# A change to a kernel

A Trainium2 kernel in raw Bass. Each change is traced through the code before it is run; then its result is given, and at the end why.

## The inputs

From the reference program:

~~~python
D_MODEL = 1024
BATCH = 1
SEQ = 256
DEPTH = 1
HEAD_DIM = 64
N_HEADS_MOBA = 8
N_HEADS_SB = 8
D_MOBA = N_HEADS_MOBA * HEAD_DIM
D_SB = N_HEADS_SB * HEAD_DIM
MOBA_BLOCK = 256
MOBA_TOP_K = 3
Q_CHUNK = 128
ROPE_THETA = 500000.0
ROPE_DIM = HEAD_DIM // 4
D_FF = 2816
FFN_RES = 0.5
EPS = 1e-6
D_IN = 3 * D_MOBA + 3 * D_SB + 2 * D_MODEL
NEG = -1e30
DEPTH_2 = 2
CHUNK = 64
N_MEM = 256
A_GROUPS = 4
A_GROUP_DIM = 128
A_WIDTH = A_GROUPS * A_GROUP_DIM
A_BLOCK = 128
FOX_HEADS = 8
FOX_HEAD_DIM = 64
FOX_WIDTH = FOX_HEADS * FOX_HEAD_DIM
Q_BLOCK = 128
POOL_WINDOWS = (2, 4, 8, 16)
POOL_GROUP_DIM = 128
POOL_WIDTH = len(POOL_WINDOWS) * POOL_GROUP_DIM
CONV_WIDTH = 512
CONV_K = 3
MIX_WIDTH = 1024
EVEN_IN = 2 * A_WIDTH + 3 * FOX_WIDTH + FOX_HEADS
ODD_IN = POOL_WIDTH + 3 * CONV_WIDTH
XA_HEADS = 4
XA_HEAD_DIM = 128
XA_WIDTH = XA_HEADS * XA_HEAD_DIM
D_FF_2 = -(-(8 * D_MODEL) // (3 * 256)) * 256
N_EVEN = (DEPTH_2 + 1) // 2
N_ODD = DEPTH_2 // 2
def setup_inputs(seed=0):
    out = dict(first_inputs(seed))
    for name, value in second_inputs(seed + 1).items():
        if name != "x":
            out[name + "_2"] = value
    return out
def setup_inputs(seed=0):
    import zlib
    import numpy as np
    out = dict(_drawn_inputs(seed))
    spreads = {}
    factors = {'b_gate': 8.0,
     'g_xa_2': 8.0,
     'g_mem_2': 5.558,
     'xa_gq_2': 8.0,
     'xa_gk_2': 8.0,
     'e_g_qn_2': 5.912,
     'e_g_kn_2': 5.207,
     'o_s_pool_2': 2.95}
    for name, (base, spread) in spreads.items():
        noise = np.random.default_rng([zlib.crc32(name.encode()), seed]).standard_normal(out[name].shape)
        drawn = base * np.exp(spread * noise) if base else spread * noise
        out[name] = __import__('jax').numpy.asarray(drawn.astype(out[name].dtype))
    for name, factor in factors.items():
        out[name] = (out[name] * factor).astype(out[name].dtype)
    return out
~~~

## The kernel

This version passes the check below. Parts that the changes do not touch are left out, as marked.

~~~python
from contextlib import ExitStack
import numpy as np
import concourse.bass as bass
from concourse import mybir
from concourse.alu_op_type import AluOpType as ALU
F32 = mybir.dt.float32
F32R = mybir.dt.float32r
I32 = mybir.dt.int32
U16 = mybir.dt.uint16
ACT = mybir.ActivationFunctionType
AX = mybir.AxisListType
P = 128
T = 256
NT = T // P
D = 1024
KT = D // P
FF = 2816
FC = 256
NFC = FF // FC
# ... lines 20 to 31 left out
STREAM = [("ffn0", 66), ("w_in", 40), ("branch_sb", 4), ("branch_moba", 4), ("w_out", 8),
          ("ffn1", 66), ("mem_k0", 4), ("mem_v0", 4), ("e_in", 20), ("mem_k1", 4), ("mem_v1", 4), ("e_out", 8),
          ("xq0", 4), ("xo0", 4), ("ffn2", 66), ("o_in", 16), ("o_out", 8), ("xq1", 4), ("xo1", 4), ("ffn3", 66)]
FIRST = {}
TOTAL = 0
for _name, _count in STREAM:
    FIRST[_name] = TOTAL
# ... lines 39 to 98 left out
def two_block_kernel(nc, d, out):
    ctx = ExitStack()
    with ctx:
# ... lines 102 to 109 left out
        aTh = sb("aTh", [P, KT, T], F32R)
        aTl = sb("aTl", [P, KT, T], F32R)
        yTh = sb("yTh", [P, KT, T], F32R)
        yTl = sb("yTl", [P, KT, T], F32R)
        hTh = sb("hTh", [P, 2, T], F32R)
# ... lines 115 to 216 left out
        units_used = sem("units_used")
# ... lines 218 to 242 left out
        m0_high = sem("m0_high")
# ... lines 244 to 353 left out
        def _(sp):
# ... lines 355 to 358 left out
            def free_raw(u, c=0):
# ... lines 360 to 365 left out
                if u in Z_FREE:
                    sp.wait_ge(units_used, Z_FREE[u])
# ... lines 368 to 394 left out
            def load_ffn(f):
# ... lines 396 to 408 left out
                with sp.Fori(1, NFC - 2, 1) as c:
                    load_pass(c)
                for k in range(4):
                    load_down(u + 62 + k, f, 2 * (NFC - 2) + k)
# ... lines 413 to 480 left out
        def _(pool):
# ... lines 482 to 503 left out
            pool.wait_ge(units_used, 12)
# ... lines 505 to 528 left out
            for i in range(4):
                pool.wait_ge(units_used, 30 + 6 * i)
                pool.dma_start(gates[:, 0, 512 * i:512 * i + 512], bass.AP(bg.tensor, bg.offset + 512 * i, [[0, P], [1, 512]]))\
                    .then_inc(bias_in, 16)
            pool.wait_ge(units_used, 54)
            pool.dma_start(tri[:], d["c_tri"]).then_inc(consts_in, 16)
            pool.dma_start(causal[:], d["c_causal"]).then_inc(consts_in, 16)
            pool.wait_ge(units_used, 60)
# ... lines 537 to 548 left out
            for i in range(4):
                pool.wait_ge(units_used, FIRST["ffn1"] + 9 + 6 * i)
                pool.dma_start(memT[:, 2 * i:2 * i + 2, :], d["h_memT"][:, 2 * i:2 * i + 2, :]).then_inc(memt_in, 16)
                pool.wait_ge(units_used, FIRST["ffn1"] + 12 + 6 * i)
                pool.dma_start(mem_x[:, :, 256 * i:256 * i + 256], mv[:, :, 256 * i:256 * i + 256]).then_inc(mem_in, 16)
            for i in range(2):
                pool.wait_ge(units_used, FIRST["ffn1"] + 36 + 6 * i)
                pool.dma_start(final_gain[:, 512 * i:512 * i + 512], bass.AP(fn.tensor, fn.offset + 512 * i, [[0, P], [1, 512]]))\
                    .then_inc(fin_in, 16)
            pool.wait_ge(units_used, FIRST["ffn1"] + 48)
# ... lines 559 to 582 left out
        def _(act):
# ... lines 584 to 590 left out
            def split(u, c=0):
                u = u + LEAD
                if isinstance(c, int):
                    u, c = u + 6 * c, 0
                    if u >= TOTAL:
                        return
                act.wait_ge(loaded[SLOT[u]], 32 * NTH[u] + 32 * c)
                if u >= NSPLIT:
                    act.wait_ge(units_used, u - NSPLIT + 1 + 6 * c)
                copy(wh[:, u % NSPLIT, :], raws[SLOT[u]]).then_inc(high_done, 1)
            def splits(u, n):
                for i in range(n):
                    split(u + i)
            def xt_high_pair(norm, g):
                col = NORM_FILL[norm][1]
                act.wait_ge(xt_psum, 4 * (norm - 1) + g + 1)
                for j in range(2):
                    copy(aTh[:, 2 * g + j, :], bank[6 + g % 2][:, T * j:T * j + T],
                         vecs[:, col + 2 * g + j:col + 2 * g + j + 1]).then_inc(a_high, 1)
            def xt_high(norm, half):
                for g in (2 * half, 2 * half + 1):
                    xt_high_pair(norm, g)
            squares = [0]
            def junk_free():
                if squares[0]:
                    act.wait_ge(ssq_done, squares[0])
            def token_ssq(stat, src):
                for t in range(NT):
                    junk_free()
                    squares[0] += 1
                    act.activation(junk[:], src[:, t, :], ACT.Square,
                                   accum_out=ssq[:, 2 * stat + t:2 * stat + t + 1]).then_inc(ssq_done, 1)
            def rs(stat, t):
                return rstd[:, 2 * stat + t:2 * stat + t + 1]
            def rstd_known(stat):
                act.wait_ge(rstd_ready, RSTD_ORDER[stat] + 1)
            def load_tables(number):
                act.add_instruction(mybir.InstLoadActFuncSet(name=nc.get_next_instruction_name(), act_func_set_id=number))
            def km_split(l, n_normed):
                act.wait_ge(heads_normed, n_normed)
                halves = kz[l].rearrange("p t c -> p (t c)").bitcast(U16).rearrange("p (t c h) -> p h t c", t=NT, h=2)
                for h in range(2):
                    ins = copy(km_planes[l].rearrange("p (h t c) -> p h t c", h=2, t=NT)[:, h], halves[:, h])
                ins.then_inc(km_planed, 1)
                act.wait_ge(km_planed, l + 1)
            def km_turn(l):
                act.dma_start_transpose(km_planesT[l].rearrange("p (b r) -> p b r", r=P), km_planes[l]).then_inc(km_turned, 16)
            def km_join(l):
                act.wait_ge(km_turned, 16 * l + 16)
                turned = km_planesT[l].rearrange("p (h t k r) -> p h k t r", h=2, t=NT, k=4)
                halves = kTm[l].rearrange("p k t -> p (k t)").bitcast(U16).rearrange("p (k t r h) -> p h k t r", k=4, t=NT, h=2)
                for h in range(2):
                    ins = copy(halves[:, h], turned[:, h])
                ins.then_inc(km_joined, 1)
            def ffn(f, tail=None):
                u, norm = FIRST[f"ffn{f}"], FFN_NORM[f]
                def silu_step(c, first_bank=0):
                    for t in range(NT):
                        act.activation(silu[:, t, :], bank[first_bank + t][:, 0:FC], ACT.Silu, scale=rs(norm, t))\
                           .then_inc(silu_done, 1)
                def planes_step(c):
                    act.wait_ge(h_ready, 2 * NFC * f + 2 + 2 * c)
                    for h in range(2):
                        ins = copy(planes.rearrange("p (h t c) -> p h t c", h=2, t=NT)[:, h], hid_halves[:, h])
                    ins.then_inc(planes_done, 1)
                def turned_step(c, dst):
                    act.wait_ge(hT_joined, NFC * f + c + 1)
                    copy(dst, hT).then_inc(ht_high, 1)
                def turn_hidden():
                    act.dma_start_transpose(planesT.rearrange("p (b r) -> p b r", r=P), planes).then_inc(planes_turned, 16)
                def hidden(c, v, c6=0):
                    split(v, c6)
                    planes_step(c)
# ... lines 664 to 678 stand in the diff
                    if f > 1:
                        splits(u - 2, 2)
                    xt_high(norm, 1)
                split(u)
                if f > 0:
                    token_ssq(norm, x)
                    load_tables(SILU_SET)
                split(u + 1)
                if f == 0:
                    act.wait_ge(x_in, 32)
                    token_ssq(norm, x)
                    split(u + 2)
                rstd_known(norm)
                act.wait_ge(units_used, u + 4 if f > 0 else u + 5)
                silu_step(0, FFN_FIRST_BANK[f])
                n = 2 if f > 0 else 3
                hidden(0, u + n)
                if f == 2:
                    km_split(1, 4)
                    split(u + 4)
                    km_turn(1)
                for i in range(4 if f in (1, 3) else 5, 8):
# ... lines 701 to 717 stand in the diff
                    tail()
                splits(u + 64, 2)
            act.dma_start(vecs[:, 0:KT], d["h_vecs"][:, 0:KT]).then_inc(gain_in, 16)
            act.dma_start(xT[:, 0:1, :], xt_piece(0, 1)).then_inc(xt_in[0], 16)
            act.dma_start(xT[:, 1:2, :], xt_piece(1, 2)).then_inc(xt_in[1], 16)
            act.dma_start(xT[:, 2:4, :], xt_piece(2, 4)).then_inc(xt_in[2], 16)
            load_tables(SILU_SET)
            def first_xt_high(n, a, b):
                act.wait_ge(xt_in[n], 16)
                for k in range(a, b):
                    copy(aTh[:, k, :], xT[:, k, :], vecs[:, k:k + 1]).then_inc(a_high, 2 if k == 1 else 1)
            def early_split(u, k):
                c = slice(512 * k, 512 * k + 512)
                if k == 0:
                    act.wait_ge(first_loaded[u], 16)
                else:
                    act.wait_ge(loaded[u], 32)
                copy(wh[:, u, c], raws[u][:, c]).then_inc(first_high if k == 0 else high_done, 1)
            early_split(0, 0)
            act.wait_ge(gain_in, 16)
            act.wait_ge(x0_high, 1)
            first_xt_high(1, 1, 2)
            early_split(0, 1)
            for k in range(2):
                early_split(1, k)
            first_xt_high(2, 2, 4)
            for k in range(2):
                early_split(2, k)
            first_xt_high(3, 4, 6)
            split(3 - LEAD)
            first_xt_high(4, 6, KT)
            ffn(0)
            u0 = FIRST["w_in"]
            xt_high(1, 0)
            xt_high(1, 1)
            split(u0)
            token_ssq(1, x)
            act.wait_ge(ang_ready, 1)
            act.activation(turn_p[:], ang[:], ACT.Abs).then_inc(cos_arg, 1)
            act.activation(sin_t[:], ang[:], ACT.Sin).then_inc(rope_tab, 1)
            act.wait_ge(cos_arg, 2)
            act.activation(cos_t[:], turn_p[:], ACT.Sin).then_inc(rope_tab, 1)
            splits(u0 + 1, 3)
            rstd_known(1)
            def qt_evac(at, k, scale):
                act.wait_ge(at.qt_psum, 2 * k + 1)
                copy(qkT[:, k, 0:2, :], bank[QT_BANKS[k]][:, :], scale).then_inc(at.qt_evac_a, 1)
            def mix_high(m):
                act.wait_ge(units_used, u0 + 4 * m + 4)
                copy(z[:, 0, m, :], bank[W_IN_BANKS[m]][:, :], rs(1, 0)).then_inc(mix_evac_a, 1)
            mix_high(0)
            def scores_step(at, heads, i):
                kind, _ = heads[i]
                act.wait_ge(at.s_read, i + 1)
                if kind == "sb":
                    s = soft[:, i % 2, :]
                    link(act.activation(s, scores[:, i % 2, :], ACT.Abs))
                    link(act.activation(s, s, ACT.Exp, scale=-1.0))
# ... lines 776 to 795 left out
            def y_step(at, i, kt0):
# ... lines 797 to 800 left out
                copy(yTh[:, kt0 + j, :], bank[7][:, T * (j % 2):T * (j % 2) + T]).then_inc(at.y_high, 1)
            def head_steps(at, heads, i, kt0):
                n = len(heads)
                if i < n:
                    scores_step(at, heads, i)
                if 1 <= i <= n:
                    stick_step(at, heads, i - 1)
                if A_LAG <= i < n + A_LAG:
                    pt_step(at, i - A_LAG, 384)
                if A_LAG + 1 <= i < n + A_LAG + 1:
                    y_step(at, i - A_LAG - 1, kt0)
            def sigmoid(a):
                for t in range(NT):
                    act.activation(gates[:, t, a:a + D], gates[:, t, a:a + D], ACT.Sigmoid).then_inc(sig_done, 1)
            def mix_steps(v):
                if v in MIX_PV:
                    y_step(mix_at, 2 * MIX_PV.index(v) + 1, 0)
                if v in MIX_T and v - 1 not in MIX_SCORES:
                    pt_step(mix_at, MIX_T.index(v), 384)
                if v in MIX_SCORES:
                    scores_step(mix_at, MIX_HEADS, 2 * MIX_SCORES.index(v))
                if v - 1 in MIX_SCORES:
                    scores_step(mix_at, MIX_HEADS, 2 * MIX_SCORES.index(v - 1) + 1)
                    stick_step(mix_at, MIX_HEADS, 2 * MIX_SCORES.index(v - 1))
                    if v in MIX_T:
                        pt_step(mix_at, MIX_T.index(v), 384)
                if v - 2 in MIX_SCORES:
                    stick_step(mix_at, MIX_HEADS, 2 * MIX_SCORES.index(v - 2) + 1)
            for v in range(4, 44):
                if v == 6:
                    qt_evac(mix_at, 0, 0.125)
                if v == 10:
                    qt_evac(mix_at, 1, 1.0)
                if v == 23:
                    qt_evac(mix_at, 2, 0.125)
                split(u0 + v)
                if v == 23:
                    qt_evac(mix_at, 3, 1.0)
                mix_steps(v)
                if v % 4 == 3 and v < 24:
                    mix_high(v // 4)
                if v == 11:
                    load_tables(EXP_LN_SET)
                if v == 41:
                    act.wait_ge(gate_evac, 8)
                    sigmoid(D)
            split(FIRST["branch_moba"])
            sigmoid(0)
            splits(FIRST["branch_moba"] + 1, 3)
            def merged_high(half):
                for g in (2 * half, 2 * half + 1):
                    act.wait_ge(mgt_psum, g + 1)
                    copy(yTh[:, 2 * g:2 * g + 2, :], bank[MERGED_BANKS[g]][:, :]).then_inc(mgt_high, 1)
            merged_high(0)
            splits(FIRST["w_out"], 3)
            merged_high(1)
            splits(FIRST["w_out"] + 3, 5)
            def memory_high():
                act.wait_ge(memt_in, 64)
                for k in range(KT):
                    col = COL["g_mem_2"] + k
                    copy(yTh[:, k, :], memT[:, k, :], vecs[:, col:col + 1]).then_inc(m0_high, 1)
            ffn(1, memory_high)
            mk, u0 = FIRST["mem_k0"], FIRST["e_in"]
            act.wait_ge(mem_in, 64)
            token_ssq(MEM_STAT, mem_x)
            act.wait_ge(x_pre, 4)
            token_ssq(FINAL_STAT, x)
            def evac(n_units, bank_, stat, dst, done, func=ACT.Copy, tiles=(0,)):
                act.wait_ge(units_used, n_units)
                for t in tiles:
                    ins = act.activation(dst[:, t, :], bank[bank_ + t][:, :], func, scale=rs(stat, t))
                ins.then_inc(done, 1)
            head_squares_n = [0]
            def head_squares(src, done, dst=junk[:]):
                for sem_, n in done:
                    act.wait_ge(sem_, n)
                junk_free()
                if head_squares_n[0]:
                    act.wait_ge(hssq_done, head_squares_n[0])
                head_squares_n[0] += 1
                act.activation(dst.rearrange("p (t c) -> p t c", t=NT), src, ACT.Square).then_inc(sq_done, 1)
            splits(mk, 4)
            rstd_known(MEM_STAT)
            evac(mk + 4, 0, MEM_STAT, kz[0], memk_evac_a)
            act.wait_ge(small_in, 32)
            copy(wf_hl[:, :, 0:8], wf[:, :, :]).then_inc(wf_high, 1)
            xt_high(3, 0)
            split(mk + 4)
            xt_high(3, 1)
            split(mk + 5)
            token_ssq(3, x)
            split(mk + 6)
            head_squares(kz[0], ((memk_evac_a, 1), (memk_evac_d, 1)))
            split(mk + 7)
            evac(mk + 8, 2, MEM_STAT, vm[0], memv_evac_a)
            splits(u0, 4)
            rstd_known(3)
            evac(u0 + 4, 4, 3, z[:, :, 0, :], even_evac_a)
            split(u0 + 4)
            head_squares(z[:, :, 0, :], ((even_evac_a, 1), (even_evac_d, 1)))
            split(u0 + 5)
            km_split(0, 1)
            split(u0 + 6)
            km_turn(0)
            split(u0 + 7)
            load_tables(EXP_LN_SET)
            evac(u0 + 8, 0, 3, z[:, :, 1, :], even_evac_a)
            act.wait_ge(f_pre, 1)
            link(act.activation(logt[:], logf[:], ACT.Abs))
            link(act.activation(logt[:], logt[:], ACT.Exp, scale=-1.0))
            act.activation(logt[:], logt[:], ACT.Ln, bias=1.0).then_inc(f_log, 1)
            load_tables(GELU_SET)
            split(u0 + 8)
            head_squares(z[:, :, 1, :], ((even_evac_a, 2), (even_evac_d, 2)))
            splits(u0 + 9, 2)
            km_join(0)
            split(u0 + 11)
            evac(u0 + 12, 2, 3, z[:, :, 3, :], even_evac_a, ACT.Gelu_apprx_tanh, (0, 1))
            head_squares(z[:, :, 3, :], ((even_evac_a, 3),))
            def aug_evac(m, g, gain):
# ... lines 922 to 935 left out
            def memory_high_1(i):
                act.wait_ge(units_used, u0 + 17 + i)
                for k in (2 * i, 2 * i + 1):
                    col = COL["g_mem_2"] + KT + k
                    copy(aTh[:, k, :], memT[:, k, :], vecs[:, col:col + 1]).then_inc(a_high, 1)
# ... lines 941 to 946 left out
            for g in range(2):
                act.wait_ge(ya_psum, g + 1)
                copy(yTh[:, 2 * g:2 * g + 2, :], bank[6 + g][:, :]).then_inc(ya_high, 1)
# ... lines 950 to 958 left out
            def cross(l):
# ... lines 960 to 966 left out
                for h in range(2):
                    act.wait_ge(units_used, u + 3 + h)
# ... lines 969 to 974 left out
                for i in range(7):
# ... lines 976 to 987 left out
                    if 3 <= i:
                        act.wait_ge(at.pv_psum, 4 * l + i - 2)
                        copy(yTh[:, i - 3, :], bank[XA_Y_BANKS[(i - 3) % 2]][:, 0:T]).then_inc(at.y_high, 1)
# ... lines 991 to 1005 left out
            for g in range(4):
                act.wait_ge(yc_psum, g // 2 + 1)
                copy(yTh[:, g, :], bank[6 + g // 2][:, T * (g % 2):T * (g % 2) + T],
# ... lines 1009 to 1020 left out
            for g in range(2):
                act.wait_ge(yd_ready, g + 1)
                copy(yTh[:, 4 + 2 * g:6 + 2 * g, :], convT[:, 2 * g:2 * g + 2, :]).then_inc(yd_high, 1)
# ... lines 1024 to 1027 left out
        def _(dve):
# ... lines 1029 to 1035 left out
            def split(u, c=0):
                u = u + LEAD
                if isinstance(c, int):
                    u, c = u + 6 * c, 0
                    if u >= TOTAL:
                        return
                dve.wait_ge(high_done, u + 1 + 6 * c)
                dve.tensor_tensor(wl[:, u % NSPLIT, :], raws[SLOT[u]],
                                  wh[:, u % NSPLIT, :].bitcast(F32), ALU.subtract).then_inc(low_done, 1)
            def splits(u, n):
                for i in range(n):
                    split(u + i)
            def xt_low_pair(norm, g):
                fill, col = NORM_FILL[norm]
                dve.wait_ge(a_high, 8 * fill + 2 * g + 2)
                for j in range(2):
                    k = 2 * g + j
                    dve.scalar_tensor_tensor(aTl[:, k, :], bank[6 + g % 2][:, T * j:T * j + T],
                                             vecs[:, col + k:col + k + 1], aTh[:, k, :].bitcast(F32),
                                             ALU.mult, ALU.subtract).then_inc(a_low, 1)
            def xt_low(norm, half):
                for g in (2 * half, 2 * half + 1):
                    xt_low_pair(norm, g)
            def hand_over(alpha, banks, ready, done, norm, last_units):
                left = list(last_units)
                def update(half, t, a, b):
                    c = slice(512 * half + a, 512 * half + b)
                    return dve.scalar_tensor_tensor(x[:, t, c], bank[banks[half] + t][:, a:b], alpha, x[:, t, c],
                                                    ALU.mult, ALU.add)
                for half in range(2):
                    if half == 0 and ready[0] == ready[1]:
                        sem_, n = ready[0]
                        dve.wait_ge(sem_, n)
                        for a in (0, T):
                            update(half, 0, a, a + T)
                            update(half, 1, a, a + T).then_inc(done, 1)
                    else:
                        for t in range(NT):
                            sem_, n = ready[2 * half + t]
                            dve.wait_ge(sem_, n)
                            update(half, t, 0, 512).then_inc(done, 1)
                    if left:
                        split(left.pop(0))
                    if norm is not None:
                        xt_low(norm, half)
                for u in left:
                    split(u)
            def hand_over_units(first, n_first, n_second, banks, norm, n_left=1):
                a, b = (units_used, FIRST[first] + n_first), (units_used, FIRST[first] + n_second)
                hand_over(1.0, banks, [a, a, b, b], x_ready, norm,
                          range(FIRST[first] + n_second - n_left, FIRST[first] + n_second))
            def ffn(f, done, norm_after, tail=None):
                u, norm = FIRST[f"ffn{f}"], FFN_NORM[f]
                def mul_step(c, first_bank=0):
                    for t in range(NT):
                        dve.wait_ge(silu_done, 2 * NFC * f + t + 1 + 2 * c)
                        dve.scalar_tensor_tensor(hid[:, t, :], bank[first_bank + t][:, FC:2 * FC], rs(norm, t),
                                                 silu[:, t, :], ALU.mult, ALU.mult).then_inc(h_ready, 1)
                def join_step(c):
                    if not (isinstance(c, int) and c == 0):
                        dve.wait_ge(ht_low, NFC * f + c)
                    dve.wait_ge(planes_turned, 16 * NFC * f + 16 + 16 * c)
                    turned = planesT.rearrange("p (h t k r) -> p h k t r", h=2, t=NT, k=2)
                    for h in range(2):
                        ins = dve.tensor_copy(hT_halves[:, h], turned[:, h])
                    ins.then_inc(hT_joined, 1)
# ... lines 1102 to 1108 stand in the diff
                    turned_step(c, hTl[:, :, :], hTh[:, :, :])
# ... lines 1110 to 1116 stand in the diff
                if f == 0:
                    split(u + 2)
                mul_step(0, FFN_FIRST_BANK[f])
                n = 2 if f > 0 else 3
# ... lines 1121 to 1137 stand in the diff
                turned_step(NFC - 1, aTl[:, 6:8, :], aTh[:, 6:8, :])
                if tail is not None:
                    tail()
                split(u + 64)
                hand_over(ffn_alpha[f], [2, 4], [(acc_done, 3 * f + 1), (acc_done, 3 * f + 2), (acc_done, 3 * f + 3),
                                                 (units_used, u + 66)], done, norm_after, [u + 65])
            def first_xt_low(k):
                if k == 0:
                    dve.wait_ge(x0_high, 1)
                else:
                    dve.wait_ge(a_high, k + 1)
                dve.scalar_tensor_tensor(aTl[:, k, :], xT[:, k, :], vecs[:, k:k + 1], aTh[:, k, :].bitcast(F32),
                                         ALU.mult, ALU.subtract).then_inc(a_low, 1)
            def early_split(u, k):
                c = slice(512 * k, 512 * k + 512)
                dve.wait_ge(first_high if k == 0 else high_done, u + 1)
                dve.tensor_tensor(wl[:, u, c], raws[u][:, c], wh[:, u, c].bitcast(F32), ALU.subtract)\
                   .then_inc(first_low if k == 0 else low_done, 1)
            dve.wait_ge(gain_in, 16)
            dve.wait_ge(xt_in[0], 16)
            dve.tensor_scalar(aTh[:, 0, :], xT[:, 0, :], vecs[:, 0:1], None, ALU.mult).then_inc(x0_high, 1)
            for k in range(2):
                first_xt_low(k)
                early_split(0, k)
            for k in range(2):
                early_split(1, k)
            for k in range(2):
                first_xt_low(2 + k)
                early_split(2, k)
            first_xt_low(4)
            first_xt_low(5)
            split(3 - LEAD)
            first_xt_low(6)
            first_xt_low(7)
            def before_hand_over():
                dve.wait_ge(vecs_in, 16)
                col = COL["e_g_qn_2"]
                link(dve.tensor_scalar(vecs[0:64, col:col + 1], vecs[0:64, col:col + 1], 0.125, None, ALU.mult))
                q, k = COL["xa_gq_2"], COL["xa_gk_2"]
                link(dve.tensor_tensor(vecs[:, q:q + 2], vecs[:, q:q + 2], vecs[:, k:k + 2], ALU.mult))
                dve.wait_ge(x_in, 32)
            ffn(0, x_ready, 1, before_hand_over)
            u0 = FIRST["w_in"]
            dve.wait_ge(rstd_ready, RSTD_ORDER[1] + 1)
            dve.wait_ge(consts_in, 48)
            def evac(n_units, bank_, stat, dst, done):
                dve.wait_ge(units_used, n_units)
                dve.tensor_scalar(dst[:, 1, :], bank[bank_ + 1][:, :], rs(stat, 1), None, ALU.mult).then_inc(done, 1)
            def qt_evac(at, k, scale):
                dve.wait_ge(at.qt_psum, 2 * k + 2)
                dve.tensor_scalar(qkT[:, k, 2:4, :], bank[QT_BANKS[k] + 1][:, :].rearrange("p (h t) -> p h t", h=2), scale, None, ALU.mult)\
                   .then_inc(at.qt_evac_d, 1)
            def rotate(m):
                dve.wait_ge(mix_evac_a, m + 1)
                dve.wait_ge(mix_evac_d, m + 1)
                dve.wait_ge(rope_tab, 2)
                for t in range(NT):
                    heads = z[:, t, m, :].rearrange("p (h c) -> p h c", c=64)
# ... lines 1196 to 1202 left out
                    last = dve.tensor_tensor(rope[:, 3, r], x1, sin, ALU.mult)
                link(last)
                for t in range(NT):
# ... lines 1206 to 1209 left out
                    last = dve.tensor_tensor(x2, rope[:, 2, r], rope[:, 3, r], ALU.add)
                last.then_inc(rope_done, 1)
# ... lines 1212 to 1248 left out
            def y_step(at, i, kt0):
# ... lines 1250 to 1253 left out
                dve.tensor_tensor(yTl[:, kt0 + j, :], bank[7][:, T * (j % 2):T * (j % 2) + T],
                                  yTh[:, kt0 + j, :].bitcast(F32), ALU.subtract).then_inc(at.y_low, 1)
# ... lines 1256 to 1263 left out
            def gate_b_step(n):
                c = slice(D + 512 * n, D + 512 * n + 512)
                dve.wait_ge(units_used, FIRST["branch_sb"] + 2 * n + 2)
# ... lines 1267 to 1279 left out
            def gate_step(m):
                c = slice(512 * (m - 6), 512 * (m - 6) + 512)
                dve.wait_ge(units_used, u0 + 4 * m + 4)
# ... lines 1283 to 1314 left out
            def merge(n):
                a, b = slice(512 * n, 512 * n + 512), slice(D + 512 * n, D + 512 * n + 512)
                dve.wait_ge(units_used, FIRST["branch_moba"] + 2 + 2 * n)
# ... lines 1318 to 1320 left out
            def merged_low(half):
                for g in (2 * half, 2 * half + 1):
                    dve.wait_ge(mgt_high, g + 1)
                    dve.tensor_tensor(yTl[:, 2 * g:2 * g + 2, :], bank[MERGED_BANKS[g]][:, :],
                                      yTh[:, 2 * g:2 * g + 2, :].bitcast(F32), ALU.subtract).then_inc(mgt_low, 1)
# ... lines 1326 to 1334 left out
            def memory_low():
                for k in range(KT):
                    dve.wait_ge(m0_high, k + 1)
                    col = COL["g_mem_2"] + k
                    dve.scalar_tensor_tensor(yTl[:, k, :], memT[:, k, :], vecs[:, col:col + 1],
                                             yTh[:, k, :].bitcast(F32), ALU.mult, ALU.subtract).then_inc(m0_low, 1)
# ... lines 1341 to 1426 left out
            def memory_low_1(i):
                for k in (2 * i, 2 * i + 1):
                    col = COL["g_mem_2"] + KT + k
                    dve.wait_ge(a_high, 8 * MEM1_FILL + k + 1)
                    dve.scalar_tensor_tensor(aTl[:, k, :], memT[:, k, :], vecs[:, col:col + 1],
                                             aTh[:, k, :].bitcast(F32), ALU.mult, ALU.subtract).then_inc(a_low, 1)
# ... lines 1433 to 1449 left out
            for g in range(2):
                dve.wait_ge(ya_high, g + 1)
                dve.tensor_tensor(yTl[:, 2 * g:2 * g + 2, :], bank[6 + g][:, :], yTh[:, 2 * g:2 * g + 2, :].bitcast(F32),
# ... lines 1453 to 1468 left out
            def cross(l):
# ... lines 1470 to 1472 left out
                def q_pair(h):
                    dve.wait_ge(units_used, u + 3 + h)
# ... lines 1475 to 1481 left out
                for i in range(7):
# ... lines 1483 to 1502 left out
                    for j in {4: (0, 1), 5: (2,), 6: (3,)}.get(i, ()):
                        dve.wait_ge(at.y_high, 4 * l + j + 1)
                        dve.tensor_tensor(yTl[:, j, :], bank[XA_Y_BANKS[j % 2]][:, 0:T], yTh[:, j, :].bitcast(F32),
# ... lines 1506 to 1520 left out
            for g in range(4):
                dve.wait_ge(yc_high, 2 * (g // 2) + 2)
                dve.scalar_tensor_tensor(yTl[:, g, :], bank[6 + g // 2][:, T * (g % 2):T * (g % 2) + T],
                                         vecs[:, COL["o_s_pool_2"] + g:COL["o_s_pool_2"] + g + 1],
                                         yTh[:, g, :].bitcast(F32), ALU.mult, ALU.subtract).then_inc(yc_low, 1)
# ... lines 1526 to 1551 left out
            for g in range(2):
                dve.wait_ge(yd_high, g + 1)
                dve.tensor_tensor(yTl[:, 4 + 2 * g:6 + 2 * g, :], convT[:, 2 * g:2 * g + 2, :],
                                  yTh[:, 4 + 2 * g:6 + 2 * g, :].bitcast(F32), ALU.subtract).then_inc(yd_low, 1)
# ... lines 1556 to 1560 left out
        def _(pe):
# ... lines 1562 to 1567 left out
            def square(u, k0, lh, ll, banks, start, stop, c=0, halfway=None):
# ... lines 1569 to 1576 left out
                ins.then_inc(units_used, 1)
            def early_unit(u, banks, k0):
                for k in range(2):
# ... lines 1580 to 1585 left out
                    for t in range(NT):
                        pe.matmul(bank[banks + t][:, :], aTh[:, k0 + k, tok(t)], wh[:, u, w], start=k0 + k == 0, stop=False)
                    pe.wait_ge(a_low, k0 + k + 1)
                    for t in range(NT):
                        pe.matmul(bank[banks + t][:, :], aTl[:, k0 + k, tok(t)], wh[:, u, w], start=False, stop=False)
                    pe.wait_ge(first_low if k == 0 else low_done, u + 1)
                    for t in range(NT):
                        ins = pe.matmul(bank[banks + t][:, :], aTh[:, k0 + k, tok(t)], wl[:, u, w], start=False, stop=False)
                ins.then_inc(units_used, 1)
            def chunk(u, banks, ready=None, lh=aTh, ll=aTl, before=None, begun=0):
# ... lines 1596 to 1601 left out
                        if i == 0:
                            pe.wait_ge(sem_, n + 1)
                            second = lambda: pe.wait_ge(sem_, n + 2)
                        else:
                            pe.wait_ge(sem_, n + 2 * i + 2)
                    square(u + i, 2 * i, lh, ll, banks, i == 0, i == 3, halfway=second)
            def transposes(dst, tiles):
                for j in range(2):
                    for t in range(NT):
                        ins = pe.transpose(dst[:, T * j + P * t:T * j + P * t + P], tiles(j, t), ident[:])
                return ins
            def a_ready(norm):
                return a_low, 8 * NORM_FILL[norm][0]
            def xt_half(norm, half):
                fill = NORM_FILL[norm][0]
                for g in (2 * half, 2 * half + 1):
                    if norm in AFTER_OUT and half == 0:
                        pe.wait_ge(x_ready, 4 * (norm - 1) + g + 1)
                    elif g % 2 == 0:
                        pe.wait_ge(x_ready, 4 * (norm - 1) + 2 * half + 2)
                    if g >= 2:
                        pe.wait_ge(a_low, 8 * fill + 2 * g - 2)
                    transposes(bank[6 + g % 2], lambda j, t: x[:, t, tok(2 * g + j)]).then_inc(xt_psum, 1)
            def ffn(f, norm_after):
                u, norm = FIRST[f"ffn{f}"], FFN_NORM[f]
                acc = [[bank[2 + 2 * n + t] for n in range(2)] for t in range(NT)]
                def down(u_slot, k, n, t, start, stop, high, low):
                    w = slice(512 * n, 512 * n + 512)
                    return products(acc[t][n][:, :], high[:, k, tok(t)], low[:, k, tok(t)],
                                    wh[:, u_slot % NSPLIT, w], wl[:, u_slot % NSPLIT, w], start, stop)
                def gate_up(v, bank_, c=0, begun=0):
                    for i in range(begun, 4):
                        square(v + i, 2 * i, aTh, aTl, bank_, i == 0, i == 3, c)
                def down_unit(v, k, high, low, c=0, start=False):
                    pe.wait_ge(low_done, v + 1 + 6 * c)
                    for n in range(2):
                        for t in range(NT):
                            ins = down(v, k, n, t, start, False, high, low)
                    ins.then_inc(units_used, 1)
                def body(c, bank_=0, start=False):
                    if bank_ == 0:
                        pe.wait_ge(h_ready, 2 * NFC * f + 4 + 2 * c)
                    gate_up(u + 8, bank_, c)
                    pe.wait_ge(ht_low, NFC * f + 1 + c)
                    for k in range(2):
                        down_unit(u + 12 + k, k, hTh, hTl, c, start and k == 0)
                if f == 0:
                    for i in range(EARLY):
                        early_unit(i, (FFN_FIRST_BANK[f], 0)[FRONT[i][0]], 2 * FRONT[i][1])
                    chunk(u + 1, FFN_FIRST_BANK[f], a_ready(norm), begun=2)
                    gate_up(u + 4, 0, begun=1)
                    pe.wait_ge(ident_in, 16)
                else:
                    chunk(u, FFN_FIRST_BANK[f], a_ready(norm), before={1: lambda: xt_half(norm, 1)})
                    gate_up(u + 4, 0)
                body(0, 6, True)
                with pe.Fori(1, NFC - 3, 1) as c:
                    body(c)
# ... lines 1660 to 1666 stand in the diff
                    for t in range(NT):
                        if n == 1 and t == 1 and norm_after is not None:
                            xt_half(norm_after, 0)
                        for k in range(2):
                            ins = down(u + 64 + k, k, n, t, False, k == 1, aTh[:, 6:8, :], aTl[:, 6:8, :])
                            if n == 1 and t == 1:
                                ins.then_inc(units_used, 1)
                        if n == 0 or t == 0:
                            ins.then_inc(acc_done, 1)
            def out_unit(name, order, i, banks, lh=yTh, ll=yTl, k0=0, halfway=None):
                n, g = order[i]
                last = max(pair for _, pair in order)
                square(FIRST[name] + i, k0 + 2 * g, lh, ll, banks[n], g == 0, g == last, halfway=halfway)
            pe.wait_ge(const_set, 1)
            def warm_up(n):
                for _ in range(n):
                    pe.matmul(bank[0][:, :], zeros[:, 0:P], zeros[:, :], start=True, stop=True)
            warm_up(WARM_UP)
            pe.wait_ge(const_set, 4)
            ffn(0, 1)
            u0 = FIRST["w_in"]
            def qt(at, k, m, ready):
                ready()
                if k >= 1:
                    pe.wait_ge(at.qt_evac_a, k)
                    pe.wait_ge(at.qt_evac_d, k)
                for g in range(2):
                    transposes(bank[QT_BANKS[k] + g], lambda j, t: z[:, t, m, tok(2 * g + j)]).then_inc(at.qt_psum, 1)
            def evacuated(n):
                pe.wait_ge(mix_evac_a, n)
                pe.wait_ge(mix_evac_d, n)
            def score_operands(heads, i):
                kind, h = heads[i]
                if kind == "fox":
                    return augT[0:66, 0, h, :], augT[0:66, 1, h, :]
                r = slice(64 * (h % 2), 64 * (h % 2) + 64)
                m = 0 if kind == "sb" else 2
                return qkT[r, m, h // 2, :], qkT[r, m + 1, h // 2, :]
            def scores(at, heads, members):
                last = members[-1]
                if last >= 2:
                    pe.wait_ge(at.s_read, last - 1)
                qk = [(i, score_operands(heads, i)) for i in members]
                for i, (q, k) in qk:
                    pe.matmul(bank[4 + i % 2][:, 0:P], q[:, 0:P], k[:, 0:P], start=True, stop=True)
                for i, (q, k) in qk:
                    pe.matmul(bank[4 + i % 2][:, P:3 * P], q[:, P:T], k[:, 0:T], start=True, stop=True).then_inc(at.s_psum, 1)
            def transpose_probs(at, heads, i):
                n_sb = sum(k == "sb" for k, _ in heads)
                if heads[i][0] == "sb":
                    pe.wait_ge(at.sb_probs, i + 1)
                else:
                    pe.wait_ge(at.sm_probs, i + 1 - n_sb)
                if i >= 1:
                    pe.wait_ge(at.pt_evac, i)
                for j in range(3):
                    ins = pe.transpose(bank[6][:, tok(j)], probs[:, i % 4, tok(j)], ident[:])
                ins.then_inc(at.pt_psum, 1)
# ... lines 1725 to 1759 left out
            for v in range(4, 44):
# ... lines 1761 to 1776 left out
                if v < 40:
# ... lines 1778 to 1782 left out
                    square(u0 + v, 2 * (v % 4), aTh, aTl, W_IN_BANKS[m], v % 4 == 0, v % 4 == 3)
                else:
# ... lines 1785 to 1789 left out
                    square(FIRST["branch_sb"] + v - 40, 2 * j, yTh, yTl, 2 * n, j == 0, j == 1)
# ... lines 1791 to 1816 left out
            chunk(mk, 0, (m0_low, 0), yTh, yTl)
            pe.wait_ge(x_pre, 2)
            chunk(mk + 4, 2, None, yTh, yTl, before={1: lambda: xt_half(3, 0), 2: lambda: xt_half(3, 1)})
# ... lines 1820 to 1824 left out
            for k in range(KT):
                w = wf_hl_flat[:, 16 * k:16 * k + P]
                pe.matmul(bank[6][:, 0:T], w, aTh[:, k, :], start=k == 0, stop=False)
                ins = pe.matmul(bank[6][:, 0:T], w, aTl[:, k, :], start=False, stop=k == KT - 1)
# ... lines 1829 to 1870 left out
            for i in range(12):
# ... lines 1872 to 1879 left out
                if i < 4:
                    pe.wait_ge(a_low, 8 * MEM1_FILL + 2 * i + 2)
                    square(FIRST["mem_k1"] + i, 2 * i, aTh, aTl, 2, i == 0, i == 3)
                elif i < 8:
                    if i == 4:
                        even_evacuated(5, 3)
                    square(FIRST["mem_v1"] + i - 4, 2 * (i - 4), aTh, aTl, 0, i == 4, i == 7)
# ... lines 1887 to 1904 left out
            def cross(l):
# ... lines 1906 to 1910 left out
                for i, (kq, h) in enumerate(QUARTERS):
# ... lines 1912 to 1914 left out
                    for k in range(4):
# ... lines 1916 to 1920 left out
                        for t in range(NT):
                            ins = products(bank[4 - 4 * h + t][:, 0:256], aTh[:, 4 * kq + k, tok(t)], aTl[:, 4 * kq + k, tok(t)],
                                           wh[:, (u + i) % NSPLIT, w], wl[:, (u + i) % NSPLIT, w],
                                           kq == 0 and k == 0, kq == 1 and k == 3)
                    ins.then_inc(units_used, 1)
# ... lines 1926 to 2045 left out
~~~

## The check

Each version is built for the chip and then run in the instruction-level simulator with its race detector on. The run must end, and the outputs must be finite and agree with the reference within bounds. A version can fail by a data race, a semaphore race, a deadlock, NaN or inf, wrong values, a read of memory that it has not written, or a refusal by the build. The simulator fills memory that was never written with NaN and refuses most reads of bytes that still belong to an earlier tile.

## Change 1, to the kernel above

~~~diff
--- before.py
+++ after.py
@@ -664,15 +664,17 @@
                     act.wait_ge(planes_done, NFC * f + c + 1)
                     split(v + 1, c6)
                     turn_hidden()
-                def body(c, bank_=0):
+                def body(c, last=False):
                     v = u + 8
                     split(v, c)
                     split(v + 1, c)
                     turned_step(c, hTh[:, :, :])
                     split(v + 2, c)
                     split(v + 3, c)
+                    if last:
+                        turned_step(c + 1, yTh[:, 4:6, :])
                     act.wait_ge(units_used, v + 4 + 6 * c)
-                    silu_step(c + 2, bank_)
+                    silu_step(c + 2)
                     hidden(c + 2, v + 4, c)
                 if f > 0:
                     xt_high(norm, 0)
@@ -701,17 +703,15 @@
                     split(u + i)
                 act.wait_ge(units_used, u + 8)
                 silu_step(1)
+                turned_step(0, hTh[:, :, :])
                 hidden(1, u + 8)
-                split(u + 10)
-                turned_step(0, hTh[:, :, :])
-                split(u + 11)
+                splits(u + 10, 2)
                 act.wait_ge(units_used, u + 12)
                 silu_step(2, 6)
                 hidden(2, u + 12)
                 with act.Fori(1, NFC - 3, 1) as c:
                     body(c)
-                body(NFC - 3)
-                turned_step(NFC - 2, aTh[:, 4:6, :])
+                body(NFC - 3, True)
                 splits(u + 62, 2)
                 turned_step(NFC - 1, aTh[:, 6:8, :])
                 if tail is not None:
@@ -1102,7 +1102,7 @@
                 def turned_step(c, low, high):
                     dve.wait_ge(ht_high, NFC * f + c + 1)
                     dve.tensor_tensor(low, hT, high.bitcast(F32), ALU.subtract).then_inc(ht_low, 1)
-                def body(c, bank_=0):
+                def body(c, last=False):
                     v = u + 8
                     split(v, c)
                     split(v + 1, c)
@@ -1110,7 +1110,9 @@
                     split(v + 2, c)
                     join_step(c + 1)
                     split(v + 3, c)
-                    mul_step(c + 2, bank_)
+                    if last:
+                        turned_step(c + 1, yTl[:, 4:6, :], yTh[:, 4:6, :])
+                    mul_step(c + 2)
                     split(v + 4, c)
                     split(v + 5, c)
                 splits(u, 2)
@@ -1121,17 +1123,14 @@
                 splits(u + n, 8 - n)
                 join_step(0)
                 mul_step(1)
-                splits(u + 8, 2)
-                split(u + 10)
                 turned_step(0, hTl[:, :, :], hTh[:, :, :])
-                split(u + 11)
+                splits(u + 8, 4)
                 join_step(1)
                 mul_step(2, 6)
                 splits(u + 12, 2)
                 with dve.Fori(1, NFC - 3, 1) as c:
                     body(c)
-                body(NFC - 3)
-                turned_step(NFC - 2, aTl[:, 4:6, :], aTh[:, 4:6, :])
+                body(NFC - 3, True)
                 split(u + 62)
                 join_step(NFC - 1)
                 split(u + 63)
@@ -1660,7 +1659,7 @@
                 body(NFC - 3)
                 pe.wait_ge(ht_low, NFC * f + NFC - 1)
                 for k in range(2):
-                    down_unit(u + 62 + k, k, aTh[:, 4:6, :], aTl[:, 4:6, :])
+                    down_unit(u + 62 + k, k, yTh[:, 4:6, :], yTl[:, 4:6, :])
                 pe.wait_ge(ht_low, NFC * f + NFC)
                 pe.wait_ge(low_done, u + 66)
                 for n in range(2):
~~~

### Trace

1. The hunks, in order.
   - ACT `body`: `bank_` becomes `last`. When set, `turned_step(c + 1, yTh[:, 4:6, :])` runs before the `units_used` wait, and `silu_step` uses its default bank 0.
   - ACT prologue and tail: `turned_step(0, hTh)` moves ahead of `hidden(1, u + 8)`; two splits are merged; `body(NFC - 3, True)` replaces a body plus a turn into `aTh[:, 4:6]`.
   - DVE `body`: the same flag, with a low turn into `yTl[:, 4:6, :]` before `mul_step`.
   - DVE prologue and tail: `turned_step(0)` moves ahead of `splits(u + 8, 4)`; the turn into `aTl[:, 4:6]` goes.
   - PE: `down_unit(u + 62 + k, ...)` reads `yTh`/`yTl[:, 4:6]` instead of `aTh`/`aTl`.
   - Semaphores touched include `hT_joined`, `ht_high`, `ht_low`, `planes_turned`, `high_done`.

2. Constants needed. NFC = 2816/256 = 11, so the last body has c = 8 and its extra turn is number 9. LEAD: `high_done` is met as `u + 1` for absolute unit u; the early splits cover units 0 to 2, then `split(3 - LEAD)` covers 3, and `ffn(0)` starts with `split(0)`, which must be unit 4 for the count to hold. LEAD = 4. NSPLIT is defined in a part left out, but `down` indexes `wh[:, u_slot % NSPLIT, w]` without c inside a loop that advances 6 units a trip, so NSPLIT divides 6. With NSPLIT = 3, the old `splits(u + 62, 2)` would reach absolute u + 67 and wait for `units_used` u + 65. That needs unit u + 64, which needs `ht_low` of chunk 10, whose ACT turn comes after that very split. The passing code would hang; 1 or 2 would be worse. NSPLIT = 6.

3. Does the earlier `turned_step(0)` close a cycle? ACT waits `hT_joined` 11f + 1. DVE gives it in `join_step(0)`, which needs only `planes_turned` from `hidden(0)` and splits whose high halves ACT has already made (through `split(u + 7)`). DVE then runs `mul_step(1)` from `silu_done`, already incremented, and waits `ht_high` 11f + 1, which ACT gives before `hidden(1)`. `planes_step(1)` waits `h_ready` 11·2f + 4 from that `mul_step(1)`. `join_step(1)` waits `ht_low` 11f + 1, given by DVE just before. No cycle.

4. Are `hTh` and `hTl` free at that earlier moment? Their previous readers are the preceding ffn's down units of chunk 8, with counts up to its u + 62. ACT has passed `act.wait_ge(units_used, u + 8)` for the present ffn, and DVE's write follows ACT's through `ht_high`. Both writes are ordered behind those reads.

5. Last body, c = 8, on ACT and DVE. DVE: `turned_step(8)`, `split(v + 2)`, `join_step(9)`, `split(v + 3)`, `turned_step(9)`, `mul_step(10)`. `join_step(9)` needs `ht_low` 11f + 9 from its own turn 8, and `planes_turned` 16·11f + 160 from `hidden(9)` in ACT body 7. ACT turn 9 waits `hT_joined` 11f + 10, and DVE turn 9 waits `ht_high` 11f + 10. Both follow in order. `join_step(10)` then waits `ht_low` 11f + 10, already given, so `hT` is not overwritten while it is being read. PE body 8 waits 11f + 9, then PE waits 11f + 10 for the new operand, so the read follows both writes. No hang here.

6. Are the `yTh`/`yTl` operands legal? They were declared `[P, KT, T]` F32R exactly like `aTh`/`aTl`, so the slice `[:, 4:6, :]` has the same shape and type. The rename of `bank_` leaves no caller passing a bank to ACT or DVE `body`. The build has no objection here.

7. Why could the old destination not be written so early? `aTh` is still the operand of `gate_up(u + 8, bank_, 8)`. The new one is not read there, so turning early is sound against the gate matmuls. The remaining question is who else uses `yTh[:, 4:6]` around the end of each ffn. For f = 0 the next printed writers are the y steps of the mix phase, after `w_in` units. For f = 2 and 3 the tail shows no writer of `yTh`. For f = 1 the call is `ffn(1, memory_high)`.

8. `memory_high` runs on ACT as `tail()`, directly after `turned_step(NFC - 1, aTh[:, 6:8, :])`. It does `act.wait_ge(memt_in, 64)`, then `copy(yTh[:, k, :], memT[:, k, :], ...)` for k = 0 to 7. Iterations k = 4 and 5 overwrite exactly what PE reads in `down_unit(u + 62 + k, k, yTh[:, 4:6, :], yTl[:, 4:6, :])`. Does anything hold ACT until those reads are finished?

9. Numbers for f = 1: u = FIRST["ffn1"] = 66 + 40 + 4 + 4 + 8 = 122. The reading units are 184 and 185; completion of both means `units_used` 186. ACT's last waits before the tail:
   - `splits(u + 62, 2)` reaches absolute units 188 and 189, waiting `units_used` 188 − 6 + 1 = 183 and 189 − 6 + 1 = 184. A count of 184 means units through 183 (body 8's last down unit) are done, and neither 184 nor 185.
   - `turned_step(10)` waits `hT_joined` 22. DVE's `join_step(10)` behind it waits `ht_low` and `planes_turned`, neither of which PE increments; DVE's splits wait only `high_done`.
   - `memt_in` 64: the Pool DMAs wait at most `units_used` 122 + 9 + 18 = 149.
   - `loaded` for units 188 and 189: their free waits lie partly in left-out lines. The `Z_FREE` table is not printed, so a larger count hidden there cannot be ruled out, though a raw buffer's release has no printed tie to these down units.

10. So on the printed lines, the ACT write to `yTh[:, 4]` and `[:, 5]` and the PE matmul reads of units 184 and 185 are unordered. In the old version those units read `aTh[:, 4:6]`, which the tail does not touch, so `memory_high` needed no wait on PE. The Trainium skill (The Big Picture) states that engines run in parallel and synchronize only through semaphores, and that unsynced access to the same memory is a real hazard; no semaphore supplies the order.

11. The same fault exists on the low half. `memory_low` writes `yTl[:, k, :]` after `m0_high` k + 1, which comes only from ACT's unordered copy. The ffn(1) call on DVE is left out, but DVE `ffn` runs its tail before `split(u + 64)` and `hand_over`, whose first wait on PE is `acc_done`. If the tail is `memory_low` there, `yTl[:, 4:6]` is overwritten under the same matmuls.

12. Could PE be held up long enough to matter? After body 8, PE has 2 down units, each 4 output groups of products over 512 columns, while ACT performs `turned_step(10)` and four copies before k = 4. Some schedules may finish the reads first, but without ordering the accesses remain a race to a detector. If the write lands first, values would be wrong as a second consequence.

13. Forecast. The handshake changes close without a hang. The decisive fault is the reuse of `yTh[:, 4:6]` as the chunk 9 operand in ffn 1, where `memory_high` refills `yTh` with only `units_used` 184 behind it while the readers end at 186. The race detector should report it as a data race between ACT and PE, ahead of any comparison of outputs.

Verdict before the run: it fails with a data race (chance of passing: 5 in 100).

### Result

The version failed with a data race.

~~~text
RaceCondition: Single-core race (core 0)
WRITE(sb_yTh) without proper synchronization with prior op READ(sb_yTh) which is PE instruction #2416, but this WRITE is only synchronized with PE instructions through #2408.
Prior Instruction I-6640 :  PE Matmult out=[dt.float32@bank4_set:[[512, 128], [1, 512]]] in=[dt.float32r@sb_wl_set+4608:[[6144, 128], [1, 512]], dt.float32r@sb_yTh_set+1024:[[2048, 128], [1, 128]]] start_tensor_calc=False stop_tensor_calc=False tile_size=(128, 128) tile_position=(0, 0) 
Current Instruction I-2036 : ACT Activation out=[dt.float32r@sb_yTh_set+1024:[[2048, 128], [1, 256]]] in=[dt.float32@sb_gates_set+3072:[[4096, 128], [1, 256]], 0, dt.float32@sb_vecs_set+60:[[114, 128], [1, 1]], 0] func=ActivationFunctionType.Copy  update:S[m0_high]++1
~~~

## Trying a fix

Steps 8 to 10 found this fault. The ACT write at `yTh` offset 1024 is the k = 4 copy in `memory_high`; the PE read, with `wl` offset 4608 in slot 4, belongs to unit 184. A repair must make ACT wait for `units_used` 186, which also orders `memory_low` through `m0_high`.

~~~diff
--- before.py
+++ after.py
@@ -858,4 +858,5 @@
             def memory_high():
                 act.wait_ge(memt_in, 64)
+                act.wait_ge(units_used, FIRST["ffn1"] + 64)
                 for k in range(KT):
                     col = COL["g_mem_2"] + k
~~~

Count 186 means units 184 and 185 have finished, so neither half of chunk 9 can be overwritten under its readers. PE needs for them only `ht_low` 21 and `low_done` 185 and 186, all supplied before the tail, so the new wait closes no cycle. The remaining risk is a left-out user of `yTh` or `yTl` near ffn 2 or 3, which the early stop may have hidden. A pass is likely. Chance of passing: 87 in 100.

The patched version passed the check.

The run confirms that the wait removes the reported race and brings no deadlock or wrong value in the simulator; the patched version was not run on a chip. It cures the fault and keeps the whole change, but gives up an overlap: copies 0 to 3 need no wait. "A repair must make ACT wait for `units_used` 186" is too strong: 185 frees k = 4, 186 frees k = 5, and another buffer could serve.

## Why change 1 failed

The deciding rule is the Trainium skill's (The Big Picture): engines run in parallel and only semaphores order their accesses to shared memory. Before the change, these down units read `aTh[:, 4:6, :]` and `aTl[:, 4:6, :]`, which `memory_high` and `memory_low` do not write, so the tail needed no wait on them. By that rule a chip could read overwritten operands; that is not run.

The trace in hindsight. The forecast was right, and by the real cause. Steps 8 and 9 decided it and hold.

Step 2's inference of six slots is settled by the message, whose `wl` row is 6144 elements, 6 × 1024. Step 9 left `Z_FREE` open; the message settles that nothing there ordered the reported pair. Step 7's view of ffn 2 and 3 rested partly on left-out calls; the patched version's pass shows no fault there. Step 11 rested on the left-out DVE call, and whether the low half raced in the failing version was not reported. In the patched version the wait for 186 precedes all of ACT's increments of `m0_high`, and `memory_low` needs 5 before k = 4, so its writes follow the readers.

To carry over. When an operand moves to another buffer, find the next writer of those slices in every call, tail callbacks included, and compare the count it has waited for with the count at which the new readers finish.
